# Transformer block with pooled and differential attention, memory cross-attention and squared-ReLU MLP

A Trainium2 kernel in Tile, and a series of changes to it. Each change is traced through the code, then its result is given.

The kernel runs the block on 512 tokens of width 1024, with most matrix products made of three matmuls over `hi` and `lo` parts that Scalar and Vector, in places GpSimd, split. Weights arrive by DMA, and `weights` loads and prepares blocks ahead of the one it pops from `ready`. The MLP loops over `NG` groups and forms each block product by seven smaller ones, accumulated in PSUM banks of the tags `tr`, `sc` and `acc` and gathered into `rows` by Vector. PE runs in the written order throughout; from the `s3` step of the last group on, Vector and Scalar do too, and `finale` holds the last products, most of the final normalisation and the stores. Tile supplies the semaphores and gives each tile its slot at its first write.

## The inputs

The reference program's inputs, by name, type and shape:

~~~text
x: float32 [1, 512, 1024]
mem: float32 [1, 256, 1024]
g_mix: float32 [1, 1024]
w_in: float32 [1, 1024, 3072]
w_pool: float32 [1, 4, 128, 128]
pool_scale: float32 [1, 512]
lambda_q1: float32 [1, 64]
lambda_k1: float32 [1, 64]
lambda_q2: float32 [1, 64]
lambda_k2: float32 [1, 64]
g_subln: float32 [1, 128]
w_out: float32 [1, 1024, 1024]
g_cross: float32 [1, 1024]
g_mem: float32 [1, 1024]
w_cq: float32 [1, 1024, 1024]
w_ckv: float32 [1, 1024, 2048]
w_co: float32 [1, 1024, 1024]
g_mlp: float32 [1, 1024]
w_up: float32 [1, 1024, 4096]
w_down: float32 [1, 4096, 1024]
g_final: float32 [1024]
~~~

## The kernel

This version passes the check below. Parts that the changes do not touch are left out, as marked.

~~~python
import heapq
import math
from contextlib import ExitStack, nullcontext
import numpy as np
import concourse.bass as bass
import concourse.tile as tile
from concourse import mybir
from concourse._compat import with_exitstack
F32 = mybir.dt.float32
F32R = mybir.dt.float32r
AF = mybir.ActivationFunctionType
ALU = mybir.AluOpType
AX = mybir.AxisListType
P = 128
T = 512
D = 1024
KC = D // P
NT = T // P
M = 256
MT = M // P
FF = 4096
NG = FF // (P * KC)
H = 4
EPS = 1e-6
LAM_INIT = 0.8 - 0.6 * math.exp(-0.3 * 0)
WINDOWS = (2, 4, 8, 16)
PAD = 16
START, SPACE, SOFTMAX, ATTEND, FINISH, POOLING = 20, 6, 15, 3, 6, 23
MEMIN, EARLY, LATE = 16, [4, 5, 6, 0, 1], [2, 7, 3]
WARM = 8
ON_POOL = (1, 3, 5, 7), (1, 3, 5)
STAT1, STATM, TURN = 16, 20, 5
RIGHT_START, RIGHT_SPACE = 12, 10
CO_ORDER = 0, 4, 1, 5, 2, 6, 3, 7
PARTS = "A11", "A12", "A21", "A22"
ORDER = "A11", "A12", "s1", "s2", "s3", "A22", "s4"
CHAIN_ORDER = "A11", "s3", "s2", "A12", "s1", "A22", "s4"
CHAIN_LIST = "A11", "s3", "s1", "s2", "A12", "A22", "s4"
FIRST_ORDER = "A11", "s1", "A12", "s2", "s3", "A22", "s4"
DOWN_ORDER = "A11", "s1", "s2", "A12", "s3", "s4", "A22"
PLAN = "k0 q0 q1 k1 q2 q3 g4 k2 g5 g6 k3 g7 u0 u1 u2 u3 g0 g1 g2 g3"
G_MIX, G_CROSS, G_MEM, G_MLP, PSCALE, GSUB, LAMS = 0, 8, 16, 24, 32, 36, 37
NG_COL = LAMS
NVEC = 4 * 64
COS, SIN, MASK, RCNT = 0, 512, 1024, 1536
NCST = RCNT + 4 * PAD
@with_exitstack
def block_kernel(ctx: ExitStack, tc: tile.TileContext, x0g, xT, memT, wv, wm, wst, wcq, wdn, wckv, wpool, vecs, csts, idn, gfin, out):
    nc = tc.nc
    ctx.enter_context(tc.manual_schedule(engines={mybir.EngineType.PE}))
    pool = ctx.enter_context(tc.tile_pool(name="sb", bufs=1))
    first, early = ExitStack(), ExitStack()
    stage = first.enter_context(tc.tile_pool(name="stage", bufs=1))
    apool = early.enter_context(tc.tile_pool(name="early", bufs=1))
    mid, late = {}, {}
    psum = ctx.enter_context(tc.tile_pool(name="ps", bufs=1, space=bass.MemoryType.PSUM))
# ... lines 57 to 63 left out
    def nm(s):
        uid[0] += 1
        return f"{s}_{uid[0]}"
    EARLY_TAGS = ("at", "gate", "padu", "pad", "cst")
    STAGE_TAGS = ("tmp", "ss", "rstd", "rrow", "rscr", "ssm", "mrstd")
    LATE_TAGS = ("tmp", "mraw", "mhl", "sums", "few", "raws")
    MID_TAGS = ("mfac", "mraw")
    def sb(tag, shape, bufs, dt=F32):
        if tag in MID_TAGS and not late:
            return mid["pool"].tile(shape, dt, tag=tag, name=nm(tag), bufs=bufs)
        if tag in STAGE_TAGS and not late:
            return stage.tile(shape, dt, tag=tag, name=nm(tag), bufs=bufs)
        p = apool if tag in EARLY_TAGS else late["pool"] if tag in LATE_TAGS else pool
        return p.tile(shape, dt, tag=tag, name=nm(tag), bufs=bufs)
    def tmp(dt=F32):
        return sb("tmp", [P, T], 3 if late else 10, dt)
    def small(n=1):
        return sb("small", [P, 4], 24)[:, :n]
    def pair(tag, bufs):
        return sb(tag, [P, 2, T], bufs, F32R)
    def ps(tag, bufs):
        return psum.tile([P, T], F32, tag=tag, name=nm(tag), bufs=bufs)
    def acc():
        return ps("acc", 2)
    def f(ap):
        return ap.bitcast(F32)
    V = nc.vector
    G = nc.gpsimd
    WPOOL = ()
    ROPE_E, MERGE_E, MLO_E, ZLO_E = G, G, G, G
    S = nc.scalar
    def mm3(o, lh, ll, rh, rl, start, stop, free=False):
        nc.tensor.matmul(o, lh, rh, start=start, stop=False, skip_group_check=free)
        nc.tensor.matmul(o, lh, rl, start=False, stop=False, skip_group_check=free)
        nc.tensor.matmul(o, ll, rh, start=False, stop=stop, skip_group_check=free)
    def split(hi, lo, src, eng=V):
        S.copy(hi, src)
        eng.tensor_tensor(lo, src, f(hi), op=ALU.subtract)
# ... lines 102 to 105 left out
    FIRST = NG_COL + M
# ... lines 107 to 123 left out
    def add(src):
        blocks.append(src)
        return len(blocks) - 1
    raw, ready, made = {}, {}, set()
    def fetch(key, src, tag, bufs):
        if key not in raw:
            raw[key] = sb(tag, [P, D], bufs)
            nc.sync.dma_start(raw[key], src)
        return raw[key]
    def part(key, name):
        n = PARTS.index(name)
        if key[0] == "dn":
            return wdn[KC * key[1] + 2 * n + key[3]]
        return (wcq if key[0] == "cq" else wst)[4 * key[1] + n]
    def sibling(key, name):
        return key[:2] + (name,) + key[3:]
# ... lines 140 to 161 left out
    def combined(key):
        if key[2] in ("s2", "s4"):
            r = raw[sibling(key, "s1")]
            if key[0] != "dn" or key[2] == "s2":
                V.tensor_tensor(r, r, raw[sibling(key, "A11" if key[2] == "s2" else "A12")], op=ALU.add)
            return r
        return raw[key]
    def prep(i):
        if i >= len(blocks) or i in made:
            return
        made.add(i)
        load(i)
        r = combined(blocks[i]) if isinstance(blocks[i], tuple) else raw[i]
        if i >= FIRST_UP and (i - FIRST_UP + 4) % 5 > 2:
            hi = sb("mhl", [P, D], 4, F32R)
            lo = sb("mhl", [P, D], 4, F32R)
        else:
            hi = sb("whi", [P, D], 3, F32R)
            lo = sb("wlo", [P, D], 3, F32R)
        if i == 0:
            V.tensor_copy(hi[:, :T], r[:, :T])
            V.tensor_tensor(lo[:, :T], r[:, :T], f(hi[:, :T]), op=ALU.subtract)
            split(hi[:, T:], lo[:, T:], r[:, T:])
        elif i == 1:
            for c in (slice(T), slice(T, D)):
                split(hi[:, c], lo[:, c], r[:, c])
        else:
            split(hi, lo, r, G if i in WPOOL else V)
        if isinstance(blocks[i], tuple) and blocks[i][0] == "dn" and blocks[i][2] == "s2":
            nc.gpsimd.dma_start(r, part(blocks[i], "A12"), accum_op=ALU.add)
        ready[i] = (hi, lo)
    def weights(i):
        far = 4 if i >= FIRST_UP else 0
        for j in range(i, i + 4 + far):
            if j < FIRST_CQ or (mid if j < FIRST_UP else late):
                load(j)
        for j in range(i, i + 3 + far // 4):
            if j < FIRST_CQ or (mid if j < FIRST_UP else late):
                prep(j)
        return ready.pop(i)
    def rsqrt(dst, ssum, scale, v, l, by=None):
        V.tensor_scalar(v, ssum, scale, EPS, op0=ALU.mult, op1=ALU.add)
        S.activation(l, ssum, AF.Ln, bias=eps, scale=scale)
        S.activation(dst, l, AF.Exp, scale=-0.5)
        S.activation(l, dst, AF.Square)
        V.scalar_tensor_tensor(l, l, -0.5, v, op0=ALU.mult, op1=ALU.mult)
        if by is not None:
            by(dst)
        V.scalar_tensor_tensor(dst, l, 1.5, dst, op0=ALU.add, op1=ALU.mult)
    def split_sq(sq, w, eng=V):
        hi = tmp(F32R)[:, :w]
        lo = tmp(F32R)[:, :w]
        split(hi, lo, sq, eng)
        return hi, lo
    def bcast_sum(o, hi, lo):
        nc.tensor.matmul(o, ones, hi, start=True, stop=False)
        nc.tensor.matmul(o, ones, lo, start=False, stop=True)
    def rstd_full(sp, scratch, w=T):
        o = ps("tr", 2)[:, :w]
        bcast_sum(o, *sp)
        r = sb("rstd", [P, w], 1) if w == T else sb("mrstd", [P, w], 1)[:, :w]
        rsqrt(r, o, 1.0 / D, scratch, tmp()[:, :w])
        return r
    def rstd_rows(sp, n):
        hi, lo = sp
        o = ps("tr", 2)
        for i in range(n):
            c = slice(i * P, (i + 1) * P)
            nc.tensor.matmul(o[:, 2 * i:2 * i + 2], hi[:, c], ones[:, :2], start=True, stop=False)
            nc.tensor.matmul(o[:, 2 * i:2 * i + 2], lo[:, c], ones[:, :2], start=False, stop=True)
        r = sb("rrow", [P, 16], 2)[:, :2 * n]
        rsqrt(r, o[:, :2 * n], 1.0 / D, sb("rscr", [P, 8], 4)[:, :2 * n], sb("rscr", [P, 8], 4)[:, :2 * n])
        return r
    def accumulate(ss, k, src, w=T):
        if k == 0:
            S.activation(ss, src, AF.Square)
        else:
            sq = tmp()[:, :w]
            S.activation(sq, src, AF.Square)
            V.tensor_tensor(ss, ss, sq, op=ALU.add)
    def scaled(hi, lo, src, g):
        S.activation(hi, src, AF.Copy, scale=g)
        V.scalar_tensor_tensor(lo, src, g, f(hi), op0=ALU.mult, op1=ALU.subtract)
    clock = [0]
    due = []
    def after(steps, fn, *args):
        heapq.heappush(due, (clock[0] + steps, uid[0], fn, args))
        uid[0] += 1
    def run_due():
        while due and due[0][0] <= clock[0]:
            _, _, fn, args = heapq.heappop(due)
            fn(*args)
    def tick(n=1):
        for _ in range(n):
            clock[0] += 1
            run_due()
    def flush():
        while due:
            clock[0] = max(clock[0], due[0][0])
            run_due()
    def tile_mm(o, w, rhs, ks=range(KC), first=True, last=True):
        ks = list(ks)
        for n, k in enumerate(ks):
            c = slice(k * P, (k + 1) * P)
            mm3(o, w[0][:, c], w[1][:, c], rhs[k][0], rhs[k][1],
                first and n == 0, last and n == len(ks) - 1)
            tick()
    WU, WQ, WK, WGATE, WOUT, WCO = 0, 4, 8, 12, 20, 28
# ... lines 270 to 284 left out
    FIRST_CQ = len(blocks)
# ... lines 286 to 290 left out
    FIRST_UP = len(blocks)
# ... lines 292 to 298 left out
    def W(*key):
        return weights(where[key])
# ... lines 301 to 304 left out
    def load_x(k):
        xr[k] = tmp()
        nc.sync.dma_start(xr[k], xT[:, k, :])
    def x_in(k):
        pr = pair("xg", 8)
        for c in (slice(M), slice(M, T)) if k == 0 else (slice(T),):
            scaled(pr[:, 0, c], pr[:, 1, c], xr[k][:, c], vec[:, G_MIX + k:G_MIX + k + 1])
        xg[k] = (pr[:, 0, :], pr[:, 1, :])
# ... lines 313 to 338 left out
    def v_proj():
        o = [ps("sc", 3), ps("sc", 3), ps("sc", 3), ps("av", 1)]
        tbs = [slice(i * P, (i + 1) * P) for i in range(NT)]
        for b in range(4):
            wh, wl = W("v", b)
            for kk in range(2):
                k = 2 * b + kk
                if k not in xg:
                    x_in(k)
                c = slice(kk * T, (kk + 1) * T)
                for some in (range(2), range(2, NT)) if k == 0 else (range(NT),):
                    for i in some:
                        nc.tensor.matmul(o[i], xg[k][0][:, tbs[i]], wh[:, c], start=k == 0, stop=False)
                    for i in some:
                        nc.tensor.matmul(o[i], xg[k][1][:, tbs[i]], wh[:, c], start=False, stop=False)
                    for i in some:
                        nc.tensor.matmul(o[i], xg[k][0][:, tbs[i]], wl[:, c], start=False, stop=k == KC - 1)
                accumulate(ss, k, xr[k])
        sp = split_sq(ss, T)
# ... lines 358 to 372 left out
    def qk_proj(which, h):
# ... lines 374 to 381 left out
        s = pair("s", 6)
        top, bot = slice(0, 64), slice(64, 128)
        S.copy(s[top, 0, :], a[top, :])
        V.tensor_tensor(s[bot, 0, :], a[top, :], f(s[top, 0, :]), op=ALU.subtract)
# ... lines 386 to 393 left out
    def scores(h, i):
        q, k, z = st["q", h], st["k", h], st["z", h]
        n = P * (i + 1)
        tb = slice(i * P, (i + 1) * P)
        es, sm = [], small(2)
        for c in range(2):
            o = ps("sc", 3)
            nc.tensor.matmul(o[:, :n], q[:, c, tb], k[:, c, :n], start=True, stop=False)
            nc.tensor.matmul(o[:, :n], q[:, c, tb], z[:, c, :n], start=False, stop=True)
            e, mn = tmp(), small()
            with tc.high_priority():
                V.tensor_tensor_reduce(e[:, :n], o[:, :n], mask[:, T - n:], -0.125, 3.0e38,
                                       ALU.add, ALU.min, mn)
                S.activation(e[:, :n], e[:, :n], AF.Exp, bias=mn, scale=-1.0, accum_out=sm[:, c:c + 1])
            es.append(e)
        V.reciprocal(sm, sm)
        V.tensor_tensor(sm[:, 1:2], sm[:, 1:2], st["lam"], op=ALU.mult)
        S.activation(es[1][:, :n], es[1][:, :n], AF.Copy, scale=sm[:, 1:2])
        V.scalar_tensor_tensor(es[0][:, :n], es[0][:, :n], sm[:, 0:1], es[1][:, :n],
                               op0=ALU.mult, op1=ALU.subtract)
        after(SOFTMAX, flip, h, i, es[0])
    def flip(h, i, a):
        if i == 0:
            st["at", h] = (sb("at", [P, NT, T], 2, F32R), sb("at", [P, NT, T], 2, F32R))
        at = st["at", h]
        n = P * (i + 1)
        tr = ps("tr", 2)
        for b in range(i + 1):
            nc.tensor.transpose(tr[:, b * P:(b + 1) * P], a[:, b * P:(b + 1) * P], ident)
        src = tr[:, :n].rearrange("p (b t) -> p b t", t=P)
        split(at[0][:, :i + 1, i * P:(i + 1) * P], at[1][:, :i + 1, i * P:(i + 1) * P], src)
        if i == NT - 1:
            after(ATTEND, attend, h)
    def attend(h):
        at = st["at", h]
        o = ps("av", 1)
        e = slice(h * P, (h + 1) * P)
        for b in range(NT):
            vh, vl = st["v"][b]
# ... lines 433 to 437 left out
        def finish():
            s = ps("tr", 2)
            bcast_sum(s, *sp)
            y = tmp()
            rsqrt(y, s, 1.0 / P, sq, tmp(),
                  lambda r: V.scalar_tensor_tensor(r, o, st["gsub"], r, op0=ALU.mult, op1=ALU.mult))
            merge(4 + h, y)
        after(FINISH, finish)
    gate, mixed, pooled = {}, {}, {}
    def gate_proj(m):
# ... lines 448 to 452 left out
        S.activation(t, g, AF.Abs)
        S.activation(t, t, AF.Exp, scale=-1.0)
        S.activation(t, t, AF.Ln, bias=one_f[:, 0:1])
        V.scalar_tensor_tensor(g, g, 0.0, t, op0=ALU.min, op1=ALU.subtract)
# ... lines 457 to 460 left out
    def merge(m, y):
        eng = MERGE_E if m < 4 else V
        eng.tensor_tensor(y, y, gate.pop(m), op=ALU.mult)
        pr = pair("mix", 8)
        split(pr[:, 0, :], pr[:, 1, :], y, MLO_E if m < 4 else V)
        mixed[m] = (pr[:, 0, :], pr[:, 1, :])
    def pool_weights():
        r = sb("wraw", [P, D], 3)[:, :T]
        nc.sync.dma_start(r, wpool)
        p = pair("s", 6)
        split(p[:, 0, :], p[:, 1, :], r)
        st["wp"] = p
# ... lines 473 to 494 left out
    def pool_mix(g, sp):
        y = ps("tr", 2)
        c = slice(g * P, (g + 1) * P)
        mm3(y, st["wp"][:, 0, c], st["wp"][:, 1, c], sp[0], sp[1], True, True)
        if g % 2 == 0:
            st["pooled"] = sb("s", [P, 2, T], 6)
        t = st["pooled"][:, g % 2, :]
        S.activation(t, y, AF.Copy, scale=vec[:, PSCALE + g:PSCALE + g + 1])
        pooled[g] = t
        if g in gate:
            merge(g, t)
# ... lines 506 to 513 left out
    def residual(m, o):
        t = res[m]
        V.tensor_tensor(t, o, t, op=ALU.add)
    def projection(key, rhs, early, late, done, between=None, order=range(KC)):
        held = []
        for m in order[:3]:
            w = W(key, m)
            o = ps("sc", 3)
            tile_mm(o, w, rhs, early, True, False)
            held.append((o, w))
        if between:
            between()
        for m, (o, w) in zip(order, held):
            tile_mm(o, w, rhs, late, False, True)
            done(m, o)
        for m in order[3:]:
# ... lines 530 to 532 left out
    def mem_in():
        mg = {}
        sm = sb("ssm", [P, M], 1)
        for k2 in range(KC // 2):
            t = st["mem"][k2 // 2][:, k2 % 2 * T:(k2 % 2 + 1) * T]
            pr = pair("s", 6)
            for kk in range(2):
                k = 2 * k2 + kk
                c = slice(kk * M, (kk + 1) * M)
                scaled(pr[:, 0, c], pr[:, 1, c], t[:, c], vec[:, G_MEM + k:G_MEM + k + 1])
                accumulate(sm, k, t[:, c], M)
# ... lines 544 to 546 left out
        def stats():
            st["mrstd"] = rstd_full(sp, sm, M)
            st["mrow"] = rstd_rows(sp, MT)
        after(STATM, stats)
    def mem_k(m):
        o = acc()[:, :M]
        tile_mm(o, W("mk", m), st["mg"])
        t = tmp()[:, :M]
        V.tensor_tensor(t, o, st["mrstd"], op=ALU.mult)
        if m % 2 == 0:
            st["mkp"] = pair("mix", 8)
        p, c = st["mkp"], slice((m % 2) * M, (m % 2 + 1) * M)
        split(p[:, 0, c], p[:, 1, c], t)
        st["mk", m] = (p[:, 0, c], p[:, 1, c])
    def mem_v(half):
        o = [acc(), acc()] if half else [ps("sc", 3), ps("sc", 3)]
        for b in range(4):
            wh, wl = W("mv", half, b)
            for kk in range(2):
                k = 2 * b + kk
                c = slice(kk * T, (kk + 1) * T)
                for i in range(MT):
                    tb = slice(i * P, (i + 1) * P)
                    mm3(o[i], st["mg"][k][0][:, tb], st["mg"][k][1][:, tb], wh[:, c], wl[:, c],
                        k == 0, k == KC - 1)
                    tick()
# ... lines 573 to 576 left out
    A, B = slice(0, M), slice(M, T)
    class Right(dict):
        def __init__(self, col, tag, bufs, tag2, bufs2):
            super().__init__((n, {}) for n in ("B11", "T1", "B21", "B22", "T2", "T3", "T4"))
            self.col, self.pair, self.pair2 = col, (tag, bufs), (tag2, bufs2)
            self.kept, self.both, self.half, self.rest = {}, {}, None, []
        def parts(self, name, k, pr, c):
            self[name][k] = (pr[:, 0, c], pr[:, 1, c])
        def gain(self, m):
            return vec[:, self.col + m:self.col + m + 1]
        def add(self, m):
            k, t, g = m % 4, res[m], self.gain(m)
# ... lines 589 to 595 left out
            if m < 4:
                S.activation(x, t, AF.Copy, scale=g)
                V.tensor_tensor(x[:, B], x[:, A], x[:, B], op=ALU.subtract)
                self.kept[k] = x[:, B]
# ... lines 600 to 602 left out
                return
            S.activation(x, t, AF.Copy, scale=g)
            b12 = (self.both[k][:, 0, :] if late else tmp())[:, :M]
            S.activation(b12, res[k][:, B], AF.Copy, scale=self.gain(k))
            y = self.both[k][:, 1, :] if late else tmp()
            V.scalar_tensor_tensor(y[:, A], x[:, B], -1.0, self.kept[k], op0=ALU.mult, op1=ALU.subtract)
# ... lines 609 to 619 left out
        def finish(self, k, x, y, pr):
            split(pr[:, 0, :], pr[:, 1, :], x)
            V.scalar_tensor_tensor(y[:, A], y[:, A], -1.0, x[:, A], op0=ALU.mult, op1=ALU.subtract)
            if k % 2 == 0:
                self.half = pair(*self.pair2)
            c = slice(k % 2 * M, k % 2 * M + M)
            split(self.half[:, 0, c], self.half[:, 1, c], y[:, A])
            self.parts("T4", k, self.half, c)
        def last(self):
            for r in self.rest:
                self.finish(*r)
    ss1 = sb("ss", [P, T], 1)
    rcross = Right(G_CROSS, "xg", 8, "mfac", 6)
    def done_out(m, o):
        residual(m, o)
        accumulate(ss1, m, res[m])
    middle = ExitStack()
    def settle():
        flush()
        sb("edge", [P, 48], 1)
        early.close()
        mid["pool"] = middle.enter_context(tc.tile_pool(name="mid", bufs=1))
        for m in range(KC):
            res[m] = sb("vr", [P, T], 8)
            nc.sync.dma_start(res[m], xT[:, m, :])
        st["mem"] = [sb("mraw", [P, D], 3) for _ in range(2)]
        for j, t in enumerate(st["mem"]):
            nc.sync.dma_start(t, memT[:, 4 * j:4 * j + 4, :])
        after(MEMIN, mem_in)
    projection("out", mixed, EARLY, LATE, done_out, settle)
    sp1 = split_sq(ss1, T)
    def stats1():
        r = rstd_rows(sp1, NT)
        st["r1"] = [r[:, 2 * i:2 * i + 1] for i in range(NT)]
        V.tensor_scalar(r, r, 1.0 / 16.0, None, op0=ALU.mult)
    after(STAT1, stats1)
    cross_o = {}
    def cross_scores(h, tag, bufs):
        es = []
        for j in range(NT // 2):
            o = ps(tag, bufs)
            for b in range(2):
                i = 2 * j + b
                tb = slice(i * P, (i + 1) * P)
                for c in range(2):
                    q, k = st["cq", 2 * h + c], st["mk", 2 * h + c]
# ... lines 666 to 669 left out
            for b in range(2):
                c, r = slice(b * M, (b + 1) * M), st["r1"][2 * j + b]
                V.tensor_tensor(mx[:, b:b + 1], mx[:, b:b + 1], r, op=ALU.mult)
                S.activation(e[:, c], o[:, c], AF.Exp, bias=mx[:, b:b + 1], scale=r, accum_out=sm[:, b:b + 1])
            V.reciprocal(sm, sm)
            for b in range(2):
                c = slice(b * M, (b + 1) * M)
                V.tensor_scalar(e[:, c], e[:, c], sm[:, b:b + 1], None, op0=ALU.mult)
            es.append(e)
        st["p", h] = es
    def cross_transpose(h):
        pt = pair("mfac", 6), pair("mfac", 6)
        for j, e in enumerate(st["p", h]):
            tr = ps("tr", 2)
            for c in range(MT):
                for b in range(2):
                    nc.tensor.transpose(tr[:, (2 * c + b) * P:(2 * c + b + 1) * P],
                                        e[:, b * M + c * P:b * M + (c + 1) * P], ident)
            src = tr.rearrange("p (c t) -> p c t", c=MT)
            split(pt[0][:, :, j * M:(j + 1) * M], pt[1][:, :, j * M:(j + 1) * M], src)
        st["pt", h] = pt
    def cross_out(h):
        pt = st["pt", h]
        for dc in range(2):
            o = ps("av", 1) if (h, dc) in ((0, 0), (3, 1)) else acc()
            m = 2 * h + dc
            c = slice((m % 4) * P, (m % 4) * P + P)
            for i in range(MT):
                vh, vl = st["mv", m // 4, i]
                mm3(o, vh[:, c], vl[:, c], pt[0][:, i, :], pt[1][:, i, :], i == 0, i == MT - 1)
            pr = pair("xg", 8)
            split(pr[:, 0, :], pr[:, 1, :], o)
            cross_o[m] = (pr[:, 0, :], pr[:, 1, :])
    for m in range(KC):
        after(RIGHT_START + RIGHT_SPACE * m, rcross.add, m)
    after(RIGHT_START + RIGHT_SPACE * KC, rcross.last)
    for m in range(KC):
        mem_k(m)
    mem_v(0)
    mem_v(1)
    def seven(key, n, order, factors, finish, bank={}, homes={}):
        u, five = dict(homes), None
        def plus(new, o, old):
            if new not in u:
                u[new] = tmp()
            V.tensor_tensor(u[new], o, u[old], op=ALU.add)
        for name in order:
            o = bank.get(name) or ps("sc", 3)
            block_product(W(key, n, name), factors[RIGHT[name]], o)
            if name == "A11":
                if "P1" not in u:
                    u["P1"] = tmp()
                S.copy(u["P1"], o)
            elif name == "s2":
                plus("U2", o, "P1")
            elif name == "s1":
                five = o
            elif name == "s3":
                plus("U3", o, "U2")
                plus("C22", five, "U3")
# ... lines 730 to 732 left out
            elif name == "A12":
                plus("C11", o, "P1")
                finish("11", u["C11"], 1.0)
            elif name == "A22":
                u.setdefault("C21", u["U3"])
                plus("C21", o, "U3")
                finish("21", u["C21"], -1.0)
            elif name == "s4":
                u.setdefault("C12", u["U4"])
                plus("C12", o, "U4")
                finish("12", u["C12"], 1.0)
    own = []
    def two(t):
        return t.rearrange("p (j t) -> p j t", j=2)
    RIGHT = {"A11": "B11", "s2": "T2", "s1": "T1", "s3": "T3", "A12": "B21", "A22": "T4", "s4": "B22"}
    def block_product(w, rhs, o, onto=False):
        for i in range(2):
            for k in range(4):
                e = slice((4 * i + k) * P, (4 * i + k + 1) * P)
                mm3(o[:, i * M:(i + 1) * M], w[0][:, e], w[1][:, e], *rhs[k],
                    not onto and i == 0 and k == 0, i == 1 and k == 3, True)
                if k % 2:
                    tick()
    def quads(tag, bufs, store, j0):
        x, y = ((pair(tag, bufs), pair(tag, bufs)) for _ in range(2))
        for i in range(2):
            store(j0 + i, (x[0][:, i, :], x[1][:, i, :]))
            store(j0 + 2 + i, (y[0][:, i, :], y[1][:, i, :]))
        return {c: (q[0][:, :, h], q[1][:, :, h])
                for c, q, h in (("11", x, A), ("12", x, B), ("21", y, A), ("22", y, B))}
    def cross_query(n):
        def store(m, p):
            st["cq", m] = p
        q = quads("s", 6, store, 4 * n)
        def finish(c, t, sign):
            hi, lo = q[c]
            t = two(t)
            if sign > 0:
                split(hi, lo, t)
            else:
                S.activation(hi, t, AF.Copy, scale=sign)
                V.scalar_tensor_tensor(lo, t, sign, f(hi), op0=ALU.mult, op1=ALU.subtract)
        seven("cq", n, ORDER, rcross, finish)
# ... lines 776 to 791 left out
    def done_co(m, o):
        with tc.high_priority() if m in CO_ORDER[-2:] else nullcontext():
            residual(m, o)
            right.add(m)
        if m == KC - 1:
            right.last()
    def renew():
        flush()
        middle.close()
        first.close()
        late["pool"] = ctx.enter_context(tc.tile_pool(name="late", bufs=1))
    projection("co", cross_o, [0, 1, 2, 3, 6, 7], [4, 5], done_co, renew, CO_ORDER)
    sums = sb("sums", [P, 32], 1)
    rows = {}
    def square_sum(t, i, col):
        S.activation(tmp(), rows[t, i], AF.Square, accum_out=sums[:, col:col + 1])
    def turn(i, t):
        o = ps("tr", 2) if t % 2 else acc()
        for j in range(4):
            nc.tensor.transpose(o[:, j * P:(j + 1) * P], res[4 * i + j][:, t * P:(t + 1) * P], ident)
        rows[t, i] = sb("vr", [P, T], 8)
        S.copy(rows[t, i], o)
        square_sum(t, i, NT * i + t)
        if i and t == NT - 1:
            v = sums[:, :NT]
            V.tensor_tensor(v, v, sums[:, NT:2 * NT], op=ALU.add)
            V.tensor_scalar(v, v, 1.0 / D, EPS, op0=ALU.mult, op1=ALU.add)
            V.reciprocal(sums[:, 2 * NT:3 * NT], v)
            V.tensor_scalar(sums[:, 6 * NT:7 * NT], sums[:, 2 * NT:3 * NT], -1.0, None, op0=ALU.mult)
    for i in range(2):
        for t in range(NT):
            after(TURN + (NT + 1) * i + t, turn, i, t)
    def gather(t, i, o, c=slice(T), minus=False):
        y, o, n = rows[t, i][:, c], o[:, c], (6 if minus else 2) * NT + t
        V.scalar_tensor_tensor(y, o, sums[:, n:n + 1], y, op0=ALU.mult, op1=ALU.add)
    gf = []
    few = {}
    def begin_norm(t, c):
        few[t] = sb("few", [P, 8], 4)
        V.tensor_scalar(few[t][:, 0:1], c, 1.0 / D, EPS, op0=ALU.mult, op1=ALU.add)
    def norm(t, c, by):
        x, v, l, r = (few[t][:, j:j + 1] for j in range(4))
        V.scalar_tensor_tensor(v, c, by, x, op0=ALU.mult, op1=ALU.add)
        S.activation(l, v, AF.Ln)
        S.activation(r, l, AF.Exp, scale=-0.5)
    def refine(t):
        _, v, l, r = (few[t][:, j:j + 1] for j in range(4))
        V.tensor_tensor(l, r, r, op=ALU.mult)
        V.scalar_tensor_tensor(l, l, -0.5, v, op0=ALU.mult, op1=ALU.mult)
        V.scalar_tensor_tensor(r, l, 1.5, r, op0=ALU.add, op1=ALU.mult)
    def scale(t, i, y, eng, queue=nc.sync):
        r = few[t][:, 3:4]
        if eng is S:
            S.activation(y, y, AF.Copy, scale=r)
        else:
            V.tensor_scalar(y, y, r, None, op0=ALU.mult)
        queue.dma_start(out[t * P:(t + 1) * P, i * T:(i + 1) * T], y)
    def chained(key, n, factors, finish, u, seven):
        x, y, w = ps("sc", 3), own[n % 2], ps("sc", 3)
        for name in CHAIN_ORDER:
            o = x if name in ("A11", "A12") else w if name in ("s3", "A22") else y
            block_product(W(key, n, name), factors[RIGHT[name]], o, name in ("s2", "A12", "s1", "A22", "s4"))
            if name == "A11":
                S.copy(y, x)
            elif name == "s3":
                S.copy(seven, w)
            elif name == "s2":
                S.copy(u, y)
            elif name == "A12":
                finish("11", x, 1.0)
            elif name == "s1":
                V.tensor_tensor(seven, y, seven, op=ALU.add)
                finish("22", seven, -1.0)
            elif name == "A22":
                V.tensor_tensor(u, w, u, op=ALU.add)
                finish("21", u, -1.0)
            elif name == "s4":
                finish("12", y, 1.0)
    def up_set(n, done):
        one, both = sb("raws", [P, 2, T], 4), sb("raws", [P, 2, T], 4)
        home = {"11": one[:, 0, :], "21": one[:, 1, :], "12": both[:, 0, :], "22": both[:, 1, :]}
        def finish(c, t, sign):
            S.activation(home[c], t, AF.Relu, scale=sign)
            S.activation(home[c], home[c], AF.Square)
            if c == "21":
                done("1", one)
            elif c == "12":
                done("2", both)
        if n > 1:
            chained("up", n, right, finish, home["21"], home["22"])
            return
        if n:
            own.extend(acc() for _ in range(2))
        u = {"P1": home["12"], "U2": home["12"], "U3": home["21"], "U4": home["12"], "C11": home["11"],
             "C21": home["21"], "C22": home["22"], "C12": home["12"]}
        seven("up", n, ORDER if n else FIRST_ORDER, right, finish,
              {"A11": own[1], "s2": own[0]} if n else {}, u)
    def flat(t):
        return t.rearrange("p a t -> p (a t)")
    def factor(fac, name, t):
        hi, lo = (flat(pair("xg", 8)) for _ in range(2))
        split(hi, lo, flat(t))
        fac[name] = hi, lo
    def down_part(o, f, t, b, wt, first, h=slice(0, T)):
        for kk in range(2):
            e = slice(kk * T + h.start, kk * T + h.stop)
            c = slice((2 * b + kk) * M + t * P, (2 * b + kk) * M + (t + 1) * P)
            mm3(o[:, h], f[0][:, c], f[1][:, c], wt[0][:, e], wt[1][:, e], first and b + kk == 0, b + kk == 2, True)
        if h.start == 0:
            tick()
    ADDS = {"s1": ("22",), "s2": ("12",), "A12": ("11",), "s3": ("22",), "s4": ("12",), "A22": ("21",)}
    def begin(t, i):
        begin_norm(t, col(3 * NT + 2 * t + i))
    def early_step(t, i):
        square_sum(t, i, 3 * NT + 2 * t + i)
        if not i:
            begin(t, i)
        G.tensor_tensor(rows[t, i], rows[t, i], gf[0][:, i * T:(i + 1) * T], op=ALU.mult)
    def col(n):
        return sums[:, n:n + 1]
    def onto(t, c, o, to):
        V.scalar_tensor_tensor(to[:, c], rows[t, 1][:, c], col(NT + t), o[:, c], op0=ALU.mult, op1=ALU.add)
    def finale(fac, z, apart):
        f4, fl = fac[RIGHT["s4"]], fac[RIGHT["A22"]]
        junk = sb("mraw", [P, D], 5)
        g0, g1 = gf[0][:, :T], gf[0][:, T:]
        byd = 1.0 / D
        def squares(src, c, n):
            S.activation(junk[:, c], src, AF.Square, accum_out=col(n))
        def product(z_, name, f, t, o, ws, cs):
            for b in range(2):
                if len(ws) == b:
                    ws.append(W("dn", NG - 1, name, b))
            for c in cs:
                for b in range(2):
                    down_part(o, f, t, b, ws[b], z_, c)
        w4, wl, full = [], [], slice(0, T)
        product(False, "s4", f4, 0, z[0], w4, (full,))
        product(False, "s4", f4, 1, z[1], w4, (full,))
        product(False, "A22", fl, 0, own[0], wl, (full,))
        product(False, "A22", fl, 1, own[1], wl, (A,))
        product(False, "A22", fl, 1, apart, wl, (B,))
        ends = {}
        for t in (2, 3):
            n = 3 * NT + 2 * t
            gather(t, 0, z[t - 2])
            squares(rows[t, 0], full, n)
            if t == 2:
                begin(2, 1)
                begin(3, 1)
            ends[t] = tmp()
            V.tensor_tensor(ends[t], rows[t, 0], g0, op=ALU.mult)
            norm(t, col(n), byd)
            if t == 3:
                scale(2, 0, ends[2], V)
            refine(t)
            if t == 2:
                scale(2, 1, rows[2, 1], S)
        n, s2 = 3 * NT + 1, [col(7 * NT + t) for t in range(2)]
        squares(own[0], full, n)
        V.scalar_tensor_tensor(rows[0, 1], own[0], col(6 * NT), g1, op0=ALU.mult, op1=ALU.mult)
        norm(0, col(n), s2[0])
        scale(3, 0, ends[3], V)
        y, n = rows[1, 1], 5 * NT
        squares(own[1][:, A], A, n)
        V.scalar_tensor_tensor(y[:, A], own[1][:, A], col(6 * NT + 1), g1[:, A], op0=ALU.mult, op1=ALU.mult)
        scale(3, 1, rows[3, 1], S)
        refine(0)
        V.scalar_tensor_tensor(few[1][:, 0:1], col(n), s2[1], few[1][:, 0:1], op0=ALU.mult, op1=ALU.add)
        scale(0, 1, rows[0, 1], V)
        o = apart[:, B]
        squares(o, B, n + 1)
        norm(1, col(n + 1), s2[1])
        V.scalar_tensor_tensor(y[:, B], o, col(6 * NT + 1), g1[:, B], op0=ALU.mult, op1=ALU.mult)
        scale(0, 0, rows[0, 0], S)
        refine(1)
        scale(1, 1, y, V)
        scale(1, 0, rows[1, 0], S, nc.scalar)
    def down(g, fac, raws):
        last = g == NG - 1
        x, z = ([ps(tag, n) for _ in range(2)] for tag, n in (("tr", 2), ("sc", 3)))
        bank = {"A11": x, "s1": z, "s2": own, "A12": x, "s3": own, "s4": z, "A22": own}
        for name in DOWN_ORDER:
            if last and name == "s4":
                finale(fac, z, apart)
                return
            o, ws = bank[name], []
            for b, t in ((0, 0), (0, 1), (1, 0), (1, 1)):
                if len(ws) == b:
                    ws.append(W("dn", g, name, b))
                down_part(o[t], fac[RIGHT[name]], t, b, ws[b], name in ("A11", "s1"))
            if last and name == "s3":
                prep(where["dn", g, "A22", 1])
                apart = ps("tr", 2)
                e = mybir.EngineType
                ctx.enter_context(tc.manual_schedule(engines={e.PE, e.DVE, e.Activation}))
            for t in range(2):
                if name == "A11":
                    S.copy(own[t], x[t])
                for c in ADDS.get(name, ()):
                    row, i = 2 * (c[1] == "2") + t, int(c[0]) - 1
                    gather(row, i, o[t], minus=i == 1)
                    if last and name == "s3":
                        if t == 0:
                            q = sums[:, 2 * NT:3 * NT]
                            V.tensor_scalar(sums[:, NT:2 * NT], sums[:, :NT], -1.0, None, op0=ALU.mult)
                            V.scalar_tensor_tensor(sums[:, 7 * NT:], q, 1.0 / D, q, op0=ALU.mult, op1=ALU.mult)
                        for h, to in ((slice(T), own[0]),) if t == 0 else ((A, own[1]), (B, apart)):
                            onto(t, h, own[t], to)
                    if last and name in ("A12", "s3"):
                        early_step(row, i)
            if name == "A11":
                V.tensor_tensor(raws["12"], raws["22"], raws["12"], op=ALU.subtract)
                factor(fac, "T3", raws["12"])
            elif name == "s1":
                factor(fac, "B22", raws["22"])
            elif name == "s2":
                V.scalar_tensor_tensor(raws["12"], raws["11"], -1.0, raws["21"], op0=ALU.mult, op1=ALU.subtract)
                factor(fac, "T4", raws["12"])
    for g in range(NG):
        fac, raws = {}, {}
        def even(c, t):
            raws["1" + c] = t
            if c == "1":
                factor(fac, "B11", t)
            else:
                V.tensor_tensor(raws["11"], raws["11"], t, op=ALU.subtract)
                factor(fac, "T1", raws["11"])
        def odd(c, t):
            raws["2" + c] = t
            if c == "1":
                factor(fac, "B21", t)
            else:
                with tc.high_priority():
                    V.scalar_tensor_tensor(raws["11"], t, -1.0, raws["11"], op0=ALU.mult, op1=ALU.subtract)
                    factor(fac, "T2", raws["11"])
        up_set(2 * g, even)
        up_set(2 * g + 1, odd)
        if g == NG - 1:
            gf.append(flat(sb("mix", [P, 2, T], 8)))
            nc.sync.dma_start(gf[0], gfin)
        down(g, fac, raws)
    flush()
def _mtiles(w):
    k, n = w.shape
    return w.reshape(k // P, P, n // P, P).transpose(2, 1, 0, 3).reshape(n // P, P, k)
def _ntiles(w):
    k, n = w.shape
    return (w.reshape(k // (2 * P), 2, P, n // T, T).transpose(3, 0, 2, 1, 4)
            .reshape(-1, P, 2 * T))
def _constants():
    c = np.zeros((P, NCST), np.float32)
    e = -np.arange(0, 64, 2, dtype=np.float32) / np.float32(64)
    inv = (10000.0 ** e.astype(np.float64)).astype(np.float32)
    ang = np.arange(T, dtype=np.float32)[:, None] * inv[None, :]
    cos, sin = np.cos(ang).T, np.sin(ang).T
    for j in range(4):
        c[32 * j:32 * j + 32, COS:COS + T] = cos
        c[32 * j:32 * j + 32, SIN:SIN + T] = sin if j % 2 else -sin
    q, k = np.arange(P)[:, None], np.arange(P)[None, :]
    c[:, MASK + T - P:MASK + T] = np.where(k > q, np.float32(-1e30), np.float32(0))
    for g, w in enumerate(WINDOWS):
        cnt = np.minimum(np.arange(PAD) + 1, w).astype(np.float32)
        c[:, RCNT + PAD * g:RCNT + PAD * (g + 1)] = np.float32(1) / cnt
    return c
def _layout(i):
    w_in = i["w_in"][0]
    col = lambda a: a.reshape(-1, P).T
    wm = np.concatenate(
        [_mtiles(w_in[:, :1536]), _mtiles(w_in[:, 2048:]), _mtiles(i["w_out"][0]),
# ... lines 1062 to 1070 left out
    xT = i["x"][0].reshape(T, KC, P).transpose(2, 1, 0)
    gains = [col(i[n]) for n in ("g_mix", "g_cross", "g_mem", "g_mlp", "pool_scale", "g_subln")]
    return {
        "x0g": np.concatenate(gains + [xT[:, 0, :]], axis=1),
# ... lines 1075 to 1088 left out
def kernel(**inputs):
    import concourse.bacc as bacc
    from concourse.bass_utils import run_bass_kernel_spmd
    arrays = {n: np.ascontiguousarray(a) for n, a in
              _layout({k: np.asarray(v) for k, v in inputs.items()}).items()}
    nc = bacc.Bacc("TRN2", target_bir_lowering=False, num_devices=1)
    args = [nc.dram_tensor(n, a.shape, mybir.dt.from_np(a.dtype), kind="ExternalInput").ap()
            for n, a in arrays.items()]
    args.append(nc.dram_tensor("out", (T, D), F32, kind="ExternalOutput").ap())
# ... lines 1098 to 1102 left out
~~~

## The check

Each version is built for the chip and then run in the instruction-level simulator with its race detector on. The run must end, and the outputs must be finite and agree with the reference within bounds. A version can fail by a data race (a PSUM bank conflict among them), a semaphore race, a deadlock, NaN or inf, wrong values, a read of memory that it has not written, or a refusal by the build. The simulator fills memory that was never written with NaN and refuses most reads of bytes that still belong to an earlier tile. Tile gives a tile its slot at its first write; tiles of one tag take their slots in the order in which the code first writes them, while other ready work may be reordered; a deadlock over slots is found when the kernel is built.

## Change 1, to the kernel above

~~~diff
--- before.py
+++ after.py
@@ -900,18 +900,20 @@
         if h.start == 0:
             tick()
     ADDS = {"s1": ("22",), "s2": ("12",), "A12": ("11",), "s3": ("22",), "s4": ("12",), "A22": ("21",)}
-    def begin(t, i):
-        begin_norm(t, col(3 * NT + 2 * t + i))
-    def early_step(t, i):
-        square_sum(t, i, 3 * NT + 2 * t + i)
-        if not i:
-            begin(t, i)
-        G.tensor_tensor(rows[t, i], rows[t, i], gf[0][:, i * T:(i + 1) * T], op=ALU.mult)
+    def early_step(t, i, eng):
+        c = 3 * NT + 2 * t + i
+        square_sum(t, i, c)
+        begin_norm(t, sums[:, c:c + 1])
+        eng.tensor_tensor(rows[t, i], rows[t, i], gf[0][:, i * T:(i + 1) * T], op=ALU.mult)
     def col(n):
         return sums[:, n:n + 1]
     def onto(t, c, o, to):
         V.scalar_tensor_tensor(to[:, c], rows[t, 1][:, c], col(NT + t), o[:, c], op0=ALU.mult, op1=ALU.add)
     def finale(fac, z, apart):
+        q = sums[:, 2 * NT:3 * NT]
+        V.tensor_scalar(sums[:, NT:2 * NT], sums[:, :NT], -1.0, None, op0=ALU.mult)
+        V.scalar_tensor_tensor(sums[:, 7 * NT:], q, 1.0 / D, q, op0=ALU.mult, op1=ALU.mult)
+        onto(0, slice(T), own[0], own[0])
         f4, fl = fac[RIGHT["s4"]], fac[RIGHT["A22"]]
         junk = sb("mraw", [P, D], 5)
         g0, g1 = gf[0][:, :T], gf[0][:, T:]
@@ -936,30 +938,27 @@
             n = 3 * NT + 2 * t
             gather(t, 0, z[t - 2])
             squares(rows[t, 0], full, n)
-            if t == 2:
-                begin(2, 1)
-                begin(3, 1)
             ends[t] = tmp()
             V.tensor_tensor(ends[t], rows[t, 0], g0, op=ALU.mult)
             norm(t, col(n), byd)
-            if t == 3:
-                scale(2, 0, ends[2], V)
+            onto(1, B if t == 3 else A, own[1], apart if t == 3 else own[1])
             refine(t)
             if t == 2:
                 scale(2, 1, rows[2, 1], S)
+                scale(2, 0, ends[2], S)
         n, s2 = 3 * NT + 1, [col(7 * NT + t) for t in range(2)]
         squares(own[0], full, n)
+        scale(3, 1, rows[3, 1], S)
         V.scalar_tensor_tensor(rows[0, 1], own[0], col(6 * NT), g1, op0=ALU.mult, op1=ALU.mult)
         norm(0, col(n), s2[0])
         scale(3, 0, ends[3], V)
         y, n = rows[1, 1], 5 * NT
         squares(own[1][:, A], A, n)
         V.scalar_tensor_tensor(y[:, A], own[1][:, A], col(6 * NT + 1), g1[:, A], op0=ALU.mult, op1=ALU.mult)
-        scale(3, 1, rows[3, 1], S)
         refine(0)
         V.scalar_tensor_tensor(few[1][:, 0:1], col(n), s2[1], few[1][:, 0:1], op0=ALU.mult, op1=ALU.add)
+        o = apart[:, B]
         scale(0, 1, rows[0, 1], V)
-        o = apart[:, B]
         squares(o, B, n + 1)
         norm(1, col(n + 1), s2[1])
         V.scalar_tensor_tensor(y[:, B], o, col(6 * NT + 1), g1[:, B], op0=ALU.mult, op1=ALU.mult)
@@ -973,6 +972,7 @@
         bank = {"A11": x, "s1": z, "s2": own, "A12": x, "s3": own, "s4": z, "A22": own}
         for name in DOWN_ORDER:
             if last and name == "s4":
+                apart = ps("tr", 2)
                 finale(fac, z, apart)
                 return
             o, ws = bank[name], []
@@ -982,7 +982,6 @@
                 down_part(o[t], fac[RIGHT[name]], t, b, ws[b], name in ("A11", "s1"))
             if last and name == "s3":
                 prep(where["dn", g, "A22", 1])
-                apart = ps("tr", 2)
                 e = mybir.EngineType
                 ctx.enter_context(tc.manual_schedule(engines={e.PE, e.DVE, e.Activation}))
             for t in range(2):
@@ -991,15 +990,8 @@
                 for c in ADDS.get(name, ()):
                     row, i = 2 * (c[1] == "2") + t, int(c[0]) - 1
                     gather(row, i, o[t], minus=i == 1)
-                    if last and name == "s3":
-                        if t == 0:
-                            q = sums[:, 2 * NT:3 * NT]
-                            V.tensor_scalar(sums[:, NT:2 * NT], sums[:, :NT], -1.0, None, op0=ALU.mult)
-                            V.scalar_tensor_tensor(sums[:, 7 * NT:], q, 1.0 / D, q, op0=ALU.mult, op1=ALU.mult)
-                        for h, to in ((slice(T), own[0]),) if t == 0 else ((A, own[1]), (B, apart)):
-                            onto(t, h, own[t], to)
                     if last and name in ("A12", "s3"):
-                        early_step(row, i)
+                        early_step(row, i, G if i else V)
             if name == "A11":
                 V.tensor_tensor(raws["12"], raws["22"], raws["12"], op=ALU.subtract)
                 factor(fac, "T3", raws["12"])
~~~

The change moves the `onto` calls from the `s3` step into `finale`, the two for `own[1]` after the `A22` products in program order, allocates `apart` later, and reorders norm and scale steps. Two things are to be checked: whether `apart[:, B]` holds both the `onto` result and the `A22` product when `squares` reads it, and whether every `few[t]` is begun before `norm(t, ...)` reads it.

`apart = ps("tr", 2)` is a third tile of a tag with two slots; the two tiles of `x` held both. In `finale` the first instruction that writes it is `product(False, "A22", fl, 1, apart, wl, (B,))`. That passes `first` as False, so every matmul of `mm3` runs with `start=False`. The `x` banks were written over all 512 columns by the `A11` and `A12` products, so their written-bits are set. The Trainium skill's PSUM page states that a matmul without the starting flag adds where the bit is set.

The first matmul into `apart[:, B]` therefore reads, as its addend, bytes that an `x` tile left in the bank. `onto(1, B if t == 3 else A, ...)` fills that half only in the later pass `t == 3`. The simulator refuses the read. A second fault stands behind it: that `onto` would overwrite the product with the row term plus `own[1][:, B]`.

`early_step` calls `begin_norm` for token blocks 0 and 1 at `A12` and 2 and 3 at `s3`. All four `few` tiles are begun before `finale`, so this place holds.

Verdict: it reads memory that it has not written, or goes out of bounds.

Result: the version read memory that it had not written, or went out of bounds.

~~~text
RuntimeError: Attempt to read data for psum tensor tr_1291_6999 (id: 207) accessed memory that's potentially conflicting with
  - tr_1246_6769 (line 85, id: 203)
~~~

## Change 2, to the kernel above

~~~diff
--- before.py
+++ after.py
@@ -900,18 +900,20 @@
         if h.start == 0:
             tick()
     ADDS = {"s1": ("22",), "s2": ("12",), "A12": ("11",), "s3": ("22",), "s4": ("12",), "A22": ("21",)}
-    def begin(t, i):
-        begin_norm(t, col(3 * NT + 2 * t + i))
-    def early_step(t, i):
-        square_sum(t, i, 3 * NT + 2 * t + i)
-        if not i:
-            begin(t, i)
-        G.tensor_tensor(rows[t, i], rows[t, i], gf[0][:, i * T:(i + 1) * T], op=ALU.mult)
+    def early_step(t, i, eng):
+        c = 3 * NT + 2 * t + i
+        square_sum(t, i, c)
+        begin_norm(t, sums[:, c:c + 1])
+        eng.tensor_tensor(rows[t, i], rows[t, i], gf[0][:, i * T:(i + 1) * T], op=ALU.mult)
     def col(n):
         return sums[:, n:n + 1]
     def onto(t, c, o, to):
         V.scalar_tensor_tensor(to[:, c], rows[t, 1][:, c], col(NT + t), o[:, c], op0=ALU.mult, op1=ALU.add)
     def finale(fac, z, apart):
+        q = sums[:, 2 * NT:3 * NT]
+        V.tensor_scalar(sums[:, NT:2 * NT], sums[:, :NT], -1.0, None, op0=ALU.mult)
+        V.scalar_tensor_tensor(sums[:, 7 * NT:], q, 1.0 / D, q, op0=ALU.mult, op1=ALU.mult)
+        onto(0, slice(T), own[0], own[0])
         f4, fl = fac[RIGHT["s4"]], fac[RIGHT["A22"]]
         junk = sb("mraw", [P, D], 5)
         g0, g1 = gf[0][:, :T], gf[0][:, T:]
@@ -929,37 +931,34 @@
         product(False, "s4", f4, 0, z[0], w4, (full,))
         product(False, "s4", f4, 1, z[1], w4, (full,))
         product(False, "A22", fl, 0, own[0], wl, (full,))
-        product(False, "A22", fl, 1, own[1], wl, (A,))
-        product(False, "A22", fl, 1, apart, wl, (B,))
         ends = {}
         for t in (2, 3):
             n = 3 * NT + 2 * t
             gather(t, 0, z[t - 2])
             squares(rows[t, 0], full, n)
-            if t == 2:
-                begin(2, 1)
-                begin(3, 1)
             ends[t] = tmp()
             V.tensor_tensor(ends[t], rows[t, 0], g0, op=ALU.mult)
             norm(t, col(n), byd)
-            if t == 3:
-                scale(2, 0, ends[2], V)
+            onto(1, B if t == 3 else A, own[1], apart if t == 3 else own[1])
             refine(t)
             if t == 2:
                 scale(2, 1, rows[2, 1], S)
+                scale(2, 0, ends[2], S)
+        product(False, "A22", fl, 1, own[1], wl, (A,))
+        product(False, "A22", fl, 1, apart, wl, (B,))
         n, s2 = 3 * NT + 1, [col(7 * NT + t) for t in range(2)]
         squares(own[0], full, n)
+        scale(3, 1, rows[3, 1], S)
         V.scalar_tensor_tensor(rows[0, 1], own[0], col(6 * NT), g1, op0=ALU.mult, op1=ALU.mult)
         norm(0, col(n), s2[0])
         scale(3, 0, ends[3], V)
         y, n = rows[1, 1], 5 * NT
         squares(own[1][:, A], A, n)
         V.scalar_tensor_tensor(y[:, A], own[1][:, A], col(6 * NT + 1), g1[:, A], op0=ALU.mult, op1=ALU.mult)
-        scale(3, 1, rows[3, 1], S)
         refine(0)
         V.scalar_tensor_tensor(few[1][:, 0:1], col(n), s2[1], few[1][:, 0:1], op0=ALU.mult, op1=ALU.add)
+        o = apart[:, B]
         scale(0, 1, rows[0, 1], V)
-        o = apart[:, B]
         squares(o, B, n + 1)
         norm(1, col(n + 1), s2[1])
         V.scalar_tensor_tensor(y[:, B], o, col(6 * NT + 1), g1[:, B], op0=ALU.mult, op1=ALU.mult)
@@ -973,6 +972,7 @@
         bank = {"A11": x, "s1": z, "s2": own, "A12": x, "s3": own, "s4": z, "A22": own}
         for name in DOWN_ORDER:
             if last and name == "s4":
+                apart = ps("tr", 2)
                 finale(fac, z, apart)
                 return
             o, ws = bank[name], []
@@ -982,7 +982,6 @@
                 down_part(o[t], fac[RIGHT[name]], t, b, ws[b], name in ("A11", "s1"))
             if last and name == "s3":
                 prep(where["dn", g, "A22", 1])
-                apart = ps("tr", 2)
                 e = mybir.EngineType
                 ctx.enter_context(tc.manual_schedule(engines={e.PE, e.DVE, e.Activation}))
             for t in range(2):
@@ -991,15 +990,8 @@
                 for c in ADDS.get(name, ()):
                     row, i = 2 * (c[1] == "2") + t, int(c[0]) - 1
                     gather(row, i, o[t], minus=i == 1)
-                    if last and name == "s3":
-                        if t == 0:
-                            q = sums[:, 2 * NT:3 * NT]
-                            V.tensor_scalar(sums[:, NT:2 * NT], sums[:, :NT], -1.0, None, op0=ALU.mult)
-                            V.scalar_tensor_tensor(sums[:, 7 * NT:], q, 1.0 / D, q, op0=ALU.mult, op1=ALU.mult)
-                        for h, to in ((slice(T), own[0]),) if t == 0 else ((A, own[1]), (B, apart)):
-                            onto(t, h, own[t], to)
                     if last and name in ("A12", "s3"):
-                        early_step(row, i)
+                        early_step(row, i, G if i else V)
             if name == "A11":
                 V.tensor_tensor(raws["12"], raws["22"], raws["12"], op=ALU.subtract)
                 factor(fac, "T3", raws["12"])
~~~

The change moves the `onto` calls from the `s3` step into `finale`, places the `A22` products for `own[1]` and `apart` after the loop over `t`, and reorders norm and scale steps. Two things are to be checked: whether `onto` writes `apart[:, B]` before the non-starting `A22` matmuls accumulate there, and whether the in-order PE, Vector and Scalar streams in `finale` never wait on each other in a cycle.

`onto(1, B if t == 3 else A, ...)` writes `own[1][:, A]` in pass `t == 2` and `apart[:, B]` in pass `t == 3`. Both `A22` products for `t = 1` follow the loop. The bank of `apart` belonged to `x`, whose `A11` product started with `start=True` and covered 512 columns and 128 partitions. Its written-bits are set, and the Trainium skill's PSUM page says Vector writes leave them alone. The non-starting matmuls thus add onto Vector's sum, and only `apart[:, B]` is read later.

Data waits point to instructions emitted earlier, and the three streams keep that order, so only a slot wait could close a circle. `apart` needs a `tr` slot, and the last readers of `x` are the `A12` gathers. `few` has four tiles in four slots. With `late` filled, `tmp` has three slots: `ends` takes two, and the tiles before them are the unread outputs of `square_sum`, emitted earlier. PE's product into `own[0]` needs `onto(0, ...)`, emitted before every product of `finale`. The loop waits for the `s4` and `s3` products, and PE's last two products wait for the loop. No wait runs the other way.

Verdict: it passes the check.

Result: the version passed the check.

## Change 3, on top of change 2

~~~diff
--- before.py
+++ after.py
@@ -900,20 +900,23 @@
         if h.start == 0:
             tick()
     ADDS = {"s1": ("22",), "s2": ("12",), "A12": ("11",), "s3": ("22",), "s4": ("12",), "A22": ("21",)}
-    def early_step(t, i, eng):
+    def early_step(t, i):
         c = 3 * NT + 2 * t + i
         square_sum(t, i, c)
         begin_norm(t, sums[:, c:c + 1])
-        eng.tensor_tensor(rows[t, i], rows[t, i], gf[0][:, i * T:(i + 1) * T], op=ALU.mult)
+        V.tensor_tensor(rows[t, i], rows[t, i], gf[0][:, i * T:(i + 1) * T], op=ALU.mult)
     def col(n):
         return sums[:, n:n + 1]
-    def onto(t, c, o, to):
-        V.scalar_tensor_tensor(to[:, c], rows[t, 1][:, c], col(NT + t), o[:, c], op0=ALU.mult, op1=ALU.add)
+    def onto(t, o, o2=None):
+        v = col(NT + t)
+        for c, to in ((slice(T), o),) if o2 is None else ((A, o), (B, o2)):
+            V.scalar_tensor_tensor(to[:, c], rows[t, 1][:, c], v, o[:, c], op0=ALU.mult, op1=ALU.add)
     def finale(fac, z, apart):
         q = sums[:, 2 * NT:3 * NT]
         V.tensor_scalar(sums[:, NT:2 * NT], sums[:, :NT], -1.0, None, op0=ALU.mult)
         V.scalar_tensor_tensor(sums[:, 7 * NT:], q, 1.0 / D, q, op0=ALU.mult, op1=ALU.mult)
-        onto(0, slice(T), own[0], own[0])
+        onto(0, own[0])
+        onto(1, own[1], apart)
         f4, fl = fac[RIGHT["s4"]], fac[RIGHT["A22"]]
         junk = sb("mraw", [P, D], 5)
         g0, g1 = gf[0][:, :T], gf[0][:, T:]
@@ -931,21 +934,21 @@
         product(False, "s4", f4, 0, z[0], w4, (full,))
         product(False, "s4", f4, 1, z[1], w4, (full,))
         product(False, "A22", fl, 0, own[0], wl, (full,))
+        product(False, "A22", fl, 1, own[1], wl, (A,))
+        product(False, "A22", fl, 1, apart, wl, (B,))
         ends = {}
         for t in (2, 3):
             n = 3 * NT + 2 * t
             gather(t, 0, z[t - 2])
             squares(rows[t, 0], full, n)
+            if t == 3:
+                scale(2, 0, ends[2], V)
             ends[t] = tmp()
             V.tensor_tensor(ends[t], rows[t, 0], g0, op=ALU.mult)
             norm(t, col(n), byd)
-            onto(1, B if t == 3 else A, own[1], apart if t == 3 else own[1])
             refine(t)
             if t == 2:
                 scale(2, 1, rows[2, 1], S)
-                scale(2, 0, ends[2], S)
-        product(False, "A22", fl, 1, own[1], wl, (A,))
-        product(False, "A22", fl, 1, apart, wl, (B,))
         n, s2 = 3 * NT + 1, [col(7 * NT + t) for t in range(2)]
         squares(own[0], full, n)
         scale(3, 1, rows[3, 1], S)
@@ -991,7 +994,7 @@
                     row, i = 2 * (c[1] == "2") + t, int(c[0]) - 1
                     gather(row, i, o[t], minus=i == 1)
                     if last and name in ("A12", "s3"):
-                        early_step(row, i, G if i else V)
+                        early_step(row, i)
             if name == "A11":
                 V.tensor_tensor(raws["12"], raws["22"], raws["12"], op=ALU.subtract)
                 factor(fac, "T3", raws["12"])
~~~

The change puts both `onto` calls at the start of `finale`, returns the last `A22` products to before the loop, and moves the `early_step` multiply and `scale(2, 0, ...)` to Vector. Two things are to be checked: whether the rewritten `onto` fills `own[1][:, A]` and `apart[:, B]` from `own[1]` before the `A22` matmuls add there, and whether `refine(2)` precedes `scale(2, 0, ends[2], V)`.

`onto(1, own[1], apart)` passes `o2`, so its pairs are `(A, own[1])` and `(B, apart)`, and both read `o[:, c]` with `o` being `own[1]`. The first touches columns 0 to 255 and the second reads columns 256 to 511, so neither spoils the other. The factor `col(NT + t)` is set by the `V.tensor_scalar` at the top of `finale`. Both writes are emitted before any product there. They wait for the `s3` matmuls and gathers, and for the `tr` slot of `x`, last read by the `A12` gathers. The `A22` matmuls with `start=False` then add onto filled halves whose written-bits earlier matmuls set.

Pass `t == 2` creates `ends[2]` and calls `refine(2)`, whose last line writes column 3 of `few[2]`. `scale(2, 0, ends[2], V)` stands in pass `t == 3`, later on the same Vector stream, and `ends[3]` is another tile. The multiply in `early_step` follows `square_sum` on the same rows, so Scalar reads them unmultiplied. Each of the eight output blocks still has one `scale` call.

Verdict: it passes the check.

Result: the version passed the check.

## Change 4, on top of change 3

~~~diff
--- before.py
+++ after.py
@@ -984,7 +984,6 @@
                     ws.append(W("dn", g, name, b))
                 down_part(o[t], fac[RIGHT[name]], t, b, ws[b], name in ("A11", "s1"))
             if last and name == "s3":
-                prep(where["dn", g, "A22", 1])
                 e = mybir.EngineType
                 ctx.enter_context(tc.manual_schedule(engines={e.PE, e.DVE, e.Activation}))
             for t in range(2):
~~~

The change removes the explicit `prep` of the last `A22` weight block before the Vector and Scalar manual schedule begins, leaving that block to the look-ahead in `weights`. Two things are to be checked: whether `prep` of that block still runs before `ready.pop` needs it, and whether its splits, now inside the in-order streams, get their `hi` and `lo` slots without a cycle with PE.

`weights(i)` runs `prep(j)` over `range(i, i + 3 + far // 4)`, which begins at `i` and holds four numbers with `far` at 4. `late` is filled by `renew`, so the condition passes. Only then comes `ready.pop(i)`, so the block's own `W` call makes it if no earlier call has, and `made` prevents a second split. `product` calls `W` for both `b` before its first `down_part`, so the split is emitted ahead of every `A22` matmul.

Three block pairs fit in `whi` and `wlo`, and two fit in the four `mhl` slots. Four consecutive numbers give four different values of `(i - FIRST_UP + 4) % 5`, so at most three go to the first home and two to the second. `finale` pops four blocks, `s4` and `A22` with two each; all others already have their matmuls in the PE stream. The wanted slots are freed by those matmuls. Ahead of the split on Vector stand the `onto` calls, which need earlier results, the last of them from the `s3` products, and a `tr` slot that the `A12` gathers freed. PE's `s4` products do not read this block, so no circle closes.

Verdict: it passes the check.

Result: the version passed the check.

## Change 5, on top of change 2

~~~diff
--- before.py
+++ after.py
@@ -981,7 +981,6 @@
                     ws.append(W("dn", g, name, b))
                 down_part(o[t], fac[RIGHT[name]], t, b, ws[b], name in ("A11", "s1"))
             if last and name == "s3":
-                prep(where["dn", g, "A22", 1])
                 e = mybir.EngineType
                 ctx.enter_context(tc.manual_schedule(engines={e.PE, e.DVE, e.Activation}))
             for t in range(2):
~~~

The change drops the early `prep` call for the final `A22` block after the `s3` products, so its split is emitted from a later `W` call in `finale`. Two things are to be checked: whether the block's `hi` and `lo` slots are released by matmuls that do not depend on later Vector or Scalar work, and whether its split precedes the `A22` product into `own[0]`.

Each block takes one `hi` and one `lo` tile: three pairs fit in `whi` and `wlo`, two in the four slots of `mhl`. `weights(i)` prepares `i` to `i + 3`, whose four values of `(i - FIRST_UP + 4) % 5` differ, so a run places at most three pairs in one home and two in the other. Four blocks remain for `finale` to pop, and together they fit. Older tiles in these slots belong to popped blocks whose `down_part` matmuls are already emitted. Those matmuls use factors and banks produced by Vector and Scalar instructions that also stand earlier, so the slots come free without anything behind the split.

`product(False, "A22", fl, 0, own[0], wl, (full,))` first runs its loop over `b`, which calls `W` for both blocks and so `prep` for each before `ready.pop`. Only then does `down_part` emit matmuls. The split's Scalar copy and Vector subtract therefore precede the first `A22` product, and Tile makes PE wait for them. The later products for `own[1]` and `apart` find both entries in `wl` and call `W` no more.

Verdict: it passes the check.

Result: the version passed the check.
